# A change to a kernel

A Trainium2 kernel in Tile for eight cores. Each change is traced through the code before it is run; then its result is given, and at the end why.

## The inputs

From the reference program:

~~~python
D_MODEL = 2048
BATCH = 1
SEQ = 512
DEPTH = 1
GRID_W = 64
CTX_LEN = 256
N_HEADS = 16
QK_NOPE = 128
QK_ROPE = 64
V_DIM = 128
Q_LORA = 512
KV_LORA = 512
ROPE_THETA = 10000.0
N_FOURIER_GROUPS = 4
FOURIER_GROUP_DIM = 256
FOURIER_DIM = N_FOURIER_GROUPS * FOURIER_GROUP_DIM
KV_END = KV_LORA + QK_ROPE
IN_SPLITS = (KV_LORA, KV_END, KV_END + Q_LORA, KV_END + Q_LORA + FOURIER_DIM,
             KV_END + Q_LORA + FOURIER_DIM + D_MODEL)
IN_DIM = KV_END + Q_LORA + FOURIER_DIM + 2 * D_MODEL
PEER_HEADS = 8
N_KEYS = 128
N_EXPERTS = N_KEYS * N_KEYS
PEER_KEY_DIM = 256
PEER_HALF = PEER_KEY_DIM // 2
PEER_TOPK = 16
Q_BLOCK = 128
TOKEN_BLOCK = 128
DEEPNORM_ALPHA = (2.0 * DEPTH) ** 0.25
DEEPNORM_BETA = (8.0 * DEPTH) ** -0.25
EPS = 1e-6
kernel_name = 'hybrid_mla_fnet_peer_dit_block'
_drawn_inputs = setup_float32
def setup_float32(seed: int = 0) -> dict:
    key = jax.random.key(0)
    ks = jax.random.split(key, 24)
    L, D = DEPTH, D_MODEL
    def nrm(k, shape, s):
        return jax.random.normal(k, shape, jnp.float32) * s
    return {
        'x': nrm(ks[0], (BATCH, SEQ, D), 1.0),
        'c': nrm(ks[1], (BATCH, D), 1.0),
        'ctx': nrm(ks[2], (BATCH, CTX_LEN, D), 1.0),
        'c_ctx': nrm(ks[3], (D,), 1.0),
        'w_mod': nrm(ks[4], (L, D, 6 * D), 0.5 * D ** -0.5),
        'b_mod': nrm(ks[5], (L, 6 * D), 0.01),
        'w_in': nrm(ks[6], (L, D, IN_DIM), D ** -0.5),
        'b_in': nrm(ks[7], (L, IN_DIM), 0.01),
        'q_norm_g': 1.0 + nrm(ks[8], (L, Q_LORA), 0.01),
        'w_uq': nrm(ks[9], (L, Q_LORA, N_HEADS * (QK_NOPE + QK_ROPE)), Q_LORA ** -0.5),
        'kv_norm_g': 1.0 + nrm(ks[10], (L, KV_LORA), 0.01),
        'w_ukv': nrm(ks[11], (L, KV_LORA, N_HEADS * (QK_NOPE + V_DIM)), KV_LORA ** -0.5),
        'w_o_mla': nrm(ks[12], (L, N_HEADS * V_DIM, D), (N_HEADS * V_DIM) ** -0.5),
        'w_fourier': nrm(ks[13], (L, FOURIER_DIM, D), FOURIER_DIM ** -0.5),
        'w_out': nrm(ks[14], (L, D, D), DEEPNORM_BETA * D ** -0.5),
        'ln1_g': 1.0 + nrm(ks[15], (L, D), 0.01),
        'ln1_b': nrm(ks[16], (L, D), 0.01),
        'peer_wq': nrm(ks[17], (L, D, PEER_HEADS * PEER_KEY_DIM), D ** -0.5),
        'peer_keys': nrm(ks[18], (L, PEER_HEADS, 2, N_KEYS, PEER_HALF), PEER_HALF ** -0.5),
        'peer_u': nrm(ks[19], (L, N_EXPERTS, D), D ** -0.5),
        'peer_v': nrm(ks[20], (L, N_EXPERTS, D), DEEPNORM_BETA * PEER_HEADS ** -0.5),
        'ln2_g': 1.0 + nrm(ks[21], (L, D), 0.01),
        'ln2_b': nrm(ks[22], (L, D), 0.01),
    }
def setup_float32(seed=0):
    import zlib
    import numpy as np
    out = dict(_drawn_inputs(seed))
    spreads = {}
    factors = {'ctx': 8.0,
     'c_ctx': 6.689,
     'b_mod': 8.0,
     'b_in': 8.0,
     'q_norm_g': 8.0,
     'w_uq': 8.0,
     'kv_norm_g': 8.0,
     'ln1_g': 29.01,
     'ln1_b': 30.325,
     'ln2_g': 30.124,
     'ln2_b': 31.216,
     'peer_wq': 8.0,
     'peer_keys': 8.0,
     'peer_u': 8.0,
     'peer_v': 8.0}
    for name, (base, spread) in spreads.items():
        noise = np.random.default_rng([zlib.crc32(name.encode()), seed]).standard_normal(out[name].shape)
        drawn = base * np.exp(spread * noise) if base else spread * noise
        out[name] = __import__('jax').numpy.asarray(drawn.astype(out[name].dtype))
    for name, factor in factors.items():
        out[name] = (out[name] * factor).astype(out[name].dtype)
    return out
def setup_inputs():
    return {k: jnp.asarray(v).astype(jnp.bfloat16) for k, v in setup_float32(0).items()}
~~~

## The kernel

This version passes the check below. Parts that the changes do not touch are left out, as marked.

~~~python
import math
import numpy as np
import concourse.bass as bass
import concourse.tile as tile
from concourse import mybir
F32 = mybir.dt.float32
F16 = mybir.dt.float16
BF = mybir.dt.bfloat16
I32 = mybir.dt.int32
U32 = mybir.dt.uint32
AF = mybir.ActivationFunctionType
ALU = mybir.AluOpType
AX = mybir.AxisListType
RG = [list(range(8))]
ALL = ("core_a", "core_b", "hbm")
EPS = 1e-6
ALPHA = 2.0 ** 0.25
KB = 1024
def input_shard_spec():
    return {
        "w_uq": (None, None, ALL),
        "w_ukv": (None, None, ALL),
        "w_o_mla": (None, None, ALL),
        "w_fourier": (None, None, ALL),
        "peer_wq": (None, None, ALL),
        "peer_keys": (None, ALL, None, None, None),
        "peer_u": (None, ALL, None),
        "peer_v": (None, ALL, None),
    }
def _tables():
# ... lines 31 to 35 left out
    sel = np.zeros((64, 5, 128), np.float16)
    sel4 = np.zeros((64, 4), np.float32)
    row = np.arange(64)
    rk = (row % 16) // 2
# ... lines 40 to 47 left out
    t["iota"] = np.broadcast_to(np.arange(128, dtype=np.float16), (128, 128)).copy()
    row = np.repeat(np.arange(8, dtype=np.float32), 64)
    col = np.tile(np.arange(64, dtype=np.float32), 8)
    inv = (10000.0 ** (-np.arange(0, 32, 2, dtype=np.float32) / 32)).astype(np.float32)
    ang = np.concatenate([row[:, None] * inv, col[:, None] * inv], -1)
    cos, sin = np.cos(ang), np.sin(ang)
    idx = (p % 64) // 2
    t["ropeq"] = np.stack([cos.T[idx], sin.T[idx]], 1).astype(np.float32)
    kr = np.zeros((8, 128, 2, 96), np.float32)
    kr[:, :, 0, 64:] = 1.0
    for r in range(8):
        tok = (np.arange(4)[:, None] * 128 + r * 16 + np.arange(16)[None, :]).reshape(-1)
        kr[r, :, 0, 0:64] = cos[tok].T[idx]
        kr[r, :, 1, 0:64] = sin[tok].T[idx]
    t["ropek"] = kr
    rot = np.zeros((64, 2, 128), np.float32)
    for q in range(128):
        m = q % 64
        rot[m, 0, q] = 1.0
        rot[m ^ 1, 1, q] = -1.0 if m % 2 == 0 else 1.0
    t["rotc"] = rot
    n = np.arange(512)
    ph = 2 * np.pi * (np.outer(n, n) % 512) / 512
    c, s = np.cos(ph) / math.sqrt(512), np.sin(ph) / math.sqrt(512)
    cs = np.zeros((2, 128, 4, 512), np.float16)
    for h in range(2):
        sl = slice(h * 256, h * 256 + 256)
        full = np.concatenate([c[:, sl], -s[:, sl]], 1)
        cs[h] = full.reshape(4, 128, 512).transpose(1, 0, 2)
    t["dfts"] = cs
    n = np.arange(256)
    ph = 2 * np.pi * (np.outer(n, n) % 256) / 256
    cc = np.concatenate([np.cos(ph) / 16, np.sin(ph) / 16], 1)
    t["dftc"] = cc.reshape(2, 128, 512).transpose(1, 0, 2).astype(np.float16).copy()
    return t
LIFE = {
    "wKV": (18432, 0, 1.1), "wQ": (16384, 0, 1.3), "ropek": (768, 0, 1.2), "rotc": (1024, 0, 1.2), "wmod1": (16384, 0, 0), "xo": (4096, 0, 0), "xn": (8192, 0, 0.3), "hx32": (6144, 0.4, 0.5),
    "hxp": (6144, 0.4, 1.3), "hxs": (2048, 0.4, 1.2), "bC1": (2176, 0, 1.3), "lok": (1536, 1.1, 1.2), "krl": (384, 1.1, 1.2), "krs": (384, 1.1, 1.2),
    "krt": (768, 1.15, 1.2), "xsk": (1536, 1.1, 1.2), "sqk": (1536, 1.1, 1.2), "xgk": (1536, 1.1, 1.2), "loq": (1024, 1.3, 2), "xsq": (1024, 1.3, 2),
    "sqq": (1024, 1.3, 2), "xgq": (1024, 1.3, 2), "hxA": (16384, 0.6, 4.94),
    "wG": (24576, 0, 4.94),
    "ltsk": (1728, 1.15, 2.2), "ltsq": (1024, 1.3, 2.2), "latk": (13824, 1.15, 3.9), "latq": (8192, 1.3, 3),
    "dftc": (2048, 0, 2.5), "dfts": (4096, 0, 2.5), "fsb": (2048, 2, 2.5), "acs": (4096, 2, 2.5), "ysb": (1024, 2.4, 2.9),
    "yall": (8192, 2.4, 5.3), "gates": (4096, 4, 5.5), "wuq": (3072, 0, 3), "wukv": (4096, 0, 3.1), "ropeq": (4096, 0, 3),
    "ropew": (2048, 0.3, 3), "qT": (2048, 3, 4.9), "kT": (3072, 3, 4.9), "qr": (1024, 3, 4.9), "qa": (2048, 3, 5.5),
    "qb": (2048, 3, 5.5), "vsb": (4096, 3, 4.9), "pT0": (8192, 4, 4.9), "pT1": (8192, 4, 4.9), "pe0": (1536, 4, 4.9),
    "pe1": (1536, 4, 4.9), "pe2": (1536, 4, 4.9), "osb0": (1024, 4, 5), "osb1": (1024, 4.8, 5), "oall0": (8192, 4.5, 5.4),
    "oall1": (8192, 4.9, 5.4), "wo": (8192, 2, 5.4), "wf": (4096, 2, 5.3), "wmod2": (32768, 1.4, 4.55), "bmod2": (2048, 1.4, 4.55),
    "m2s": (4096, 4, 4.9), "csl2": (1024, 0, 4.9), "m2all": (4096, 4, 5.3), "m2hl": (4096, 4.55, 5.3), "sel": (1280, 2, 5.3), "g1b": (4096, 4, 8.2), "g2c": (1024, 4, 12),
    "wout0": (16384, 4.6, 7), "wout1": (16384, 4.6, 7), "wout2": (16384, 4.95, 7), "wout3": (16384, 4.95, 7), "xr": (2048, 2, 8.2),
    "us0": (4096, 4.6, 8.9), "us1": (4096, 4.6, 8.9), "us2": (4096, 4.6, 8.9), "us3": (4096, 4.6, 8.9), "us4": (4096, 4.95, 8.9), "us5": (4096, 4.95, 8.9), "us6": (4096, 4.95, 8.9), "us7": (4096, 4.95, 8.9), "mg": (2048, 5.3, 6.5),
    "mall": (2048, 5.3, 7), "lnrow": (4096, 2, 8.5), "lnc": (1024, 2, 12), "y1": (4096, 6.5, 8.6), "x1": (4096, 8.2, 9.7),
# ... lines 100 to 107 left out
}
LIFE["krT"] = (1536, 3.9, 4.9)
LIFE["ma"] = (2048, 5, 5.5)
for _e in range(16):
# ... lines 112 to 137 left out
def kernel(tc, ins, outs):
    nc = tc.nc
    out = outs[0]
    tabs = {k: nc.inline_tensor(v, name="tab_" + k) for k, v in _tables().items()}
    ET = mybir.EngineType
    with tc.sbuf_pool(name="big", bufs=1) as big, tc.sbuf_pool(name="sm", bufs=1) as sm, \
            tc.psum_pool(name="ps", bufs=8) as psp:
        with tc.manual_schedule(engines={ET.PE, ET.Activation, ET.DVE, ET.SP}):
            _body(tc, nc, ins, out, tabs, big, sm, psp)
def _body(tc, nc, ins, out, tabs, big, sm, psp):
    V, S, G, PE, DQ = nc.vector, nc.scalar, nc.gpsimd, nc.tensor, nc.sync
    offs = _place(195 * KB)
    seq = {}
    sync = mybir.DependencyInfo(mybir.DependencyClass.Sync, mybir.DependencyReason.DATA)
    def bc(ap, shape):
        return ap.to_broadcast(shape)
    def gather(dst, src, pat, kind="repeat", stream=None):
        with tc.collective(replica_groups=RG, shared_outs=[dst], sems=1, stream=stream) as cc:
            (recv,) = cc.sems
            inc = cc.remote_dma_broadcast_einops(dst, src, remote_sem=recv, **{kind: pat})
            cc.wait_inc(recv, inc, acquire=[dst])
    def T(shape, dt, name, bufs=1):
        key = name
        if bufs > 1 and name + "0" in offs:
            n = seq.get(name, 0)
            seq[name] = n + 1
            key = name + str(n % bufs)
        if key in offs:
            return big.tile(shape, dt, offset=offs[key], name=key, tag=key)
        return sm.tile(shape, dt, name=name, tag=name, bufs=bufs)
    def PS(shape, dt=F32):
        n = 1
        for d in shape[1:]:
            n *= d
        full = 512 if dt == F32 else 1024
        assert n <= full
        t = psp.tile([128, full], dt, name="ps", tag="ps")
        v = t[0:shape[0], 0:n]
        if len(shape) == 3:
            v = v.rearrange("p (a b) -> p a b", a=shape[1])
        elif len(shape) == 4:
            v = v.rearrange("p (a b c) -> p a b c", a=shape[1], b=shape[2])
        return v
    bigs = []
    def D(o, i, after=None, lim=3):
        d = DQ.dma_start(o, i)
        if after is not None:
            tc.add_manual_dep(d.ins, after.ins.name, sync, reason="prefetch gate")
        if len(bigs) >= lim:
            tc.add_manual_dep(d.ins, bigs[-lim].ins.name, sync, reason="prefetch depth")
        bigs.append(d)
        return d
    fillq = []
    def fill(n):
        while n > 0 and fillq:
            try:
                next(fillq[0])
                n -= 1
            except StopIteration:
                fillq.pop(0)
    pid_a = nc.scalar.partition_id()
    xo = T([96, 2048], BF, "xo")
    for a in range(4):
        S.dma_start(xo[a * 16:(a + 1) * 16, :], ins["x"][0, bass.ds(pid_a * 16 + a * 128, 16), :])
    S.dma_start(xo[64:96, :], ins["ctx"][0, bass.ds(pid_a * 32, 32), :])
    wmod1 = T([128, 16, 512], BF, "wmod1")
    wmv = ins["w_mod"][0].rearrange("(k p) n -> p k n", p=128)
    for q in range(4):
        S.dma_start(wmod1[:, q * 4:q * 4 + 4, :], wmv[:, q * 4:q * 4 + 4, bass.ds(pid_a * 512, 512)])
    c2 = T([32, 128], BF, "c2")
    DQ.dma_start(c2[0:16, :], ins["c"][0].rearrange("(k p) -> k p", p=128))
    DQ.dma_start(c2[16:32, :], ins["c_ctx"].rearrange("(k p) -> k p", p=128))
    ident = T([128, 128], F32, "ident")
    DQ.dma_start(ident[:], tabs["ident"][:])
    gkv = T([8, 128], BF, "gkv")
    DQ.dma_start(gkv[0:4, :], ins["kv_norm_g"][0].rearrange("(k p) -> k p", p=128))
    DQ.dma_start(gkv[4:8, :], ins["q_norm_g"][0].rearrange("(k p) -> k p", p=128))
    bC1 = T([1, 1088], BF, "bC1")
    DQ.dma_start(bC1[:], ins["b_in"][0:1, 0:1088])
    pid = nc.sync.partition_id()
    grp = pid // 2
    half = pid % 2
    bmod1 = T([1, 512], BF, "bmod1")
    DQ.dma_start(bmod1[:], ins["b_mod"][0:1, bass.ds(pid * 512, 512)])
    ropek = T([128, 2, 96], F32, "ropek")
    DQ.dma_start(ropek[:], tabs["ropek"][bass.ds(pid, 1)].rearrange("o p a b -> (o p) a b"))
    rotc = T([64, 2, 128], F32, "rotc")
    DQ.dma_start(rotc[:], tabs["rotc"][:])
    wKV = T([128, 16, 576], BF, "wKV")
    wQ = T([128, 16, 512], BF, "wQ")
    winv = ins["w_in"][0].rearrange("(k p) n -> p k n", p=128)
    def loadKV(q, after=None):
        D(wKV[:, q * 4:q * 4 + 4, :], winv[:, q * 4:q * 4 + 4, 0:576], after=after)
    loadKV(0)
    identb = T([128, 128], BF, "identb")
    identh = T([128, 128], F16, "identh")
    ones = T([1, 512], F16, "ones")
    V.memset(ones[:], 1.0)
    nhalf = T([128, 1], F32, "nhalf")
    V.memset(nhalf[:], -0.5)
    zrow = T([1, 512], F16, "zrow")
    V.memset(zrow[:], 0.0)
    ones32 = T([128, 128], F32, "ones32")
    G.memset(ones32[:], 1.0)
    def rstd_of(dst, src, n, scale=1.0, tag="rs"):
        t = T([128, 1], F32, tag + "_t")
        V.tensor_scalar(out=t[0:n], in0=src, scalar1=scale, scalar2=EPS, op0=ALU.mult, op1=ALU.add)
        G.tensor_tensor(out=dst, in0=t[0:n], in1=nhalf[0:n], op=ALU.pow)
    th = T([32, 128], F32, "th")
    S.activation(th[:], c2[:], AF.Tanh, scale=0.5)
    V.tensor_scalar(out=th[:], in0=th[:], scalar1=0.5, scalar2=0.5, op0=ALU.mult, op1=ALU.add)
    V.tensor_tensor(out=th[:], in0=th[:], in1=c2[:], op=ALU.mult)
    cps = PS([128, 32])
    PE.transpose(cps, th[:], ident[0:32, 0:32])
    csl = T([128, 16, 4], F16, "csl")
    V.tensor_copy(csl[:, :, 0:2], cps.rearrange("p (c k) -> p k c", c=2))
    V.tensor_tensor(out=csl[:, :, 2:4], in0=cps.rearrange("p (c k) -> p k c", c=2), in1=csl[:, :, 0:2], op=ALU.subtract)
    csl2 = T([128, 16, 32], F16, "csl2")
    G.memset(csl2[:], 0.0)
    V.tensor_copy(csl2[:, :, 0], csl[:, :, 0])
    V.tensor_copy(csl2[:, :, 1], csl[:, :, 2])
    brh2 = T([1, 32], F16, "brh2")
    V.memset(brh2[:], 0.0)
# ... lines 261 to 268 left out
        V.bn_stats(out=st[:, q, :], in_=xo[:, q * 512:(q + 1) * 512])
    mv1 = T([96, 2], F32, "mv1")
    V.bn_aggr(out=mv1[:], in_=st[:])
# ... lines 272 to 276 left out
        V.tensor_scalar(out=xn[:, sl], in0=xo[:, sl], scalar1=mv1[:, 0:1], scalar2=rs1[:], op0=ALU.subtract, op1=ALU.mult)
# ... lines 278 to 285 left out
    def xnt(b4):
        tp = PS([128, 4, 96])
        for j in range(4):
            k = b4 * 4 + j
            PE.transpose(tp[:, j, :], xn[:, k * 128:(k + 1) * 128], ident[0:96, 0:96])
        tps.append(tp)
# ... lines 292 to 303 left out
    V.tensor_tensor(out=m1c[:].rearrange("p c j -> p j c"), in0=mps[:, :, 0:2], in1=m1l[:], op=ALU.add)
# ... lines 305 to 312 left out
        loadKV(q, after=m1i if q == 1 else None)
# ... lines 314 to 320 left out
    def loadG(j, base):
        for q in range(2):
            D(wG[:, q * 8:q * 8 + 8, j * 256:(j + 1) * 256], winv[:, q * 8:q * 8 + 8, bass.ds(base, 256)])
    loadG(0, grp * 256 + 1088)
    wuq = T([128, 4, 384], BF, "wuq")
    D(wuq[:], ins["w_uq"][0].rearrange("(k p) n -> p k n", p=128))
# ... lines 327 to 330 left out
    dfts = T([128, 4, 512], F16, "dfts")
    D(dfts[:], tabs["dfts"][bass.ds(half, 1)].rearrange("o p a b -> (o p) a b"))
    ropeq = T([128, 2, 512], F32, "ropeq")
    D(ropeq[:], tabs["ropeq"][:])
    loadG(1, pid * 256 + 2112)
    loadG(2, pid * 256 + 4160)
    pk = [PS([128, 2, 192]), PS([128, 2, 192])]
    pkr = PS([64, 192])
    for t in pk:
        PE.matmul(t.rearrange("p a b -> p (a b)"), lhsT=ones[:, 0:128], rhs=zrow[:, 0:384], start=True, stop=False)
    PE.matmul(pkr, lhsT=ones[:, 0:64], rhs=zrow[:, 0:192], start=True, stop=False)
    for j in range(4):
        PE.matmul(pk[j // 2][:, j % 2, 0:96], lhsT=bC1[:, j * 128:(j + 1) * 128], rhs=ones[:, 0:96], start=False, stop=False)
    PE.matmul(pkr[:, 0:96], lhsT=bC1[:, 512:576], rhs=ones[:, 0:96], start=False, stop=False)
    PE.transpose(mt2, m1all[:], ident[0:64, 0:64])
    modc = T([128, 2, 2, 16], F32, "modc")
    for c in range(2):
        mv = mt2.rearrange("p (q r c j) -> p q r c j", q=2, r=4, c=2)
        V.tensor_copy(modc[:, c, 0, :].rearrange("p (r j) -> p r j", r=4), mv[:, 0, :, c, :])
        V.tensor_scalar(out=modc[:, c, 1, :].rearrange("p (r j) -> p r j", r=4), in0=mv[:, 1, :, c, :],
                        scalar1=1.0, scalar2=None, op0=ALU.add)
    hx32 = T([128, 16, 96], F32, "hx32")
    hxp = T([128, 16, 192], F16, "hxp")
    hxs = T([128, 16, 64], F16, "hxs")
    for b4 in range(4):
        ks = slice(b4 * 4, b4 * 4 + 4)
        for (c, lo, hi) in ((0, 0, 64), (1, 64, 96)):
            n = hi - lo
            V.tensor_tensor(out=hx32[:, ks, lo:hi], in0=tps[b4][:, :, lo:hi],
                            in1=bc(modc[:, c, 1, ks].unsqueeze(2), [128, 4, n]), op=ALU.mult)
            V.tensor_tensor(out=hx32[:, ks, lo:hi], in0=hx32[:, ks, lo:hi],
                            in1=bc(modc[:, c, 0, ks].unsqueeze(2), [128, 4, n]), op=ALU.add)
        S.copy(hxp[:, ks, 0:96], hx32[:, ks, :])
        G.tensor_tensor(out=hxp[:, ks, 96:192], in0=hx32[:, ks, :], in1=hxp[:, ks, 0:96], op=ALU.subtract)
        S.copy(hxs[:, ks, :], hxp[:, ks, 0:64])
    hxA = T([128, 8, 16, 64], F16, "hxA")
    gather(hxA[:], hxs[:], "R p k t -> S p R k t", stream="x")
    def rms(xs, sq, n, tag):
        pss = PS([128, n])
        for j in range(4):
            PE.matmul(pss, lhsT=ones32[:], rhs=sq[:, j, :], start=(j == 0), stop=(j == 3))
        t = T([128, n], F32, tag + "_t")
        V.tensor_scalar(out=t[:], in0=pss, scalar1=1.0 / 512, scalar2=EPS, op0=ALU.mult, op1=ALU.add)
        rr = T([128, n], F32, tag + "_r")
        G.tensor_tensor(out=rr[:], in0=t[:], in1=bc(nhalf[:], [128, n]), op=ALU.pow)
        return rr
    for k in range(16):
        for j in range(4):
            PE.matmul(pk[j // 2][:, j % 2, :], lhsT=wKV[:, k, j * 128:(j + 1) * 128], rhs=hxp[:, k, :], start=False, stop=(k == 15 and j % 2 == 1))
        PE.matmul(pkr, lhsT=wKV[:, k, 512:576], rhs=hxp[:, k, :], start=False, stop=(k == 15))
    lok = T([128, 4, 96], F32, "lok")
    xsk = T([128, 4, 96], F32, "xsk")
    sqk = T([128, 4, 96], F32, "sqk")
    xgk = T([128, 4, 96], F32, "xgk")
    krl = T([64, 96], F32, "krl")
    krs = T([64, 96], F32, "krs")
    for b in range(2):
        js = slice(b * 2, b * 2 + 2)
        S.copy(lok[:, js, :], pk[b][:, :, 96:192])
        V.tensor_tensor(out=xsk[:, js, :], in0=pk[b][:, :, 0:96], in1=lok[:, js, :], op=ALU.add)
        S.activation(sqk[:, js, :], xsk[:, js, :], AF.Square)
    S.copy(krl[:], pkr[:, 96:192])
    V.tensor_tensor(out=krs[:], in0=pkr[:, 0:96], in1=krl[:], op=ALU.add)
    V.tensor_tensor(out=xgk[:], in0=xsk[:], in1=bc(gcol[:, 0:4].unsqueeze(2), [128, 4, 96]), op=ALU.mult)
    pq = PS([128, 4, 128])
    PE.matmul(pq.rearrange("p a b -> p (a b)"), lhsT=ones[:, 0:128], rhs=zrow[:], start=True, stop=False)
    for j in range(4):
        PE.matmul(pq[:, j, 0:64], lhsT=bC1[:, 576 + j * 128:704 + j * 128], rhs=ones[:, 0:64], start=False, stop=False)
    def c1q(ks):
        for k in ks:
            for j in range(4):
                PE.matmul(pq[:, j, :].rearrange("p (z t) -> p z t", z=2), lhsT=wQ[:, k, j * 128:(j + 1) * 128],
                          rhs=hxp[:, k, :].rearrange("p (z t) -> p z t", z=2)[:, :, 0:64], start=False, stop=(k == 15 and j == 3))
    c1q(range(6))
    rrk = rms(xsk, sqk, 96, "rk")
    pab = PS([128, 2, 96])
    for z in range(2):
        PE.matmul(pab[:, z, :], lhsT=rotc[:, z, :], rhs=krs[:], start=True, stop=True)
    ltsk = T([128, 864], F16, "ltsk")
    krt = T([128, 2, 96], F32, "krt")
    V.tensor_tensor(out=krt[:], in0=pab, in1=ropek[:], op=ALU.mult)
    V.tensor_tensor(out=ltsk[:, 384:480], in0=krt[:, 0, :], in1=krt[:, 1, :], op=ALU.add)
    V.tensor_tensor(out=xgk[:], in0=xgk[:], in1=bc(rrk[:].unsqueeze(1), [128, 4, 96]), op=ALU.mult)
    S.copy(ltsk[:, 0:384].rearrange("p (a b) -> p a b", a=4), xgk[:])
    V.tensor_tensor(out=ltsk[:, 480:864].rearrange("p (a b) -> p a b", a=4), in0=xgk[:],
                    in1=ltsk[:, 0:384].rearrange("p (a b) -> p a b", a=4), op=ALU.subtract)
    latk = T([128, 8, 864], F16, "latk")
    gather(latk[:], ltsk[:], "R p a -> S p R a", stream="l")
    c1q(range(6, 16))
    loq = T([128, 4, 64], F32, "loq")
    xsq = T([128, 4, 64], F32, "xsq")
    sqq = T([128, 4, 64], F32, "sqq")
    xgq = T([128, 4, 64], F32, "xgq")
    S.copy(loq[:], pq[:, :, 64:128])
    V.tensor_tensor(out=xsq[:], in0=pq[:, :, 0:64], in1=loq[:], op=ALU.add)
    S.activation(sqq[:], xsq[:], AF.Square)
    V.tensor_tensor(out=xgq[:], in0=xsq[:], in1=bc(gcol[:, 4:8].unsqueeze(2), [128, 4, 64]), op=ALU.mult)
    wmod2 = T([128, 16, 1024], BF, "wmod2")
    for q in range(8):
        D(wmod2[:, q * 2:q * 2 + 2, :], wmv[:, q * 2:q * 2 + 2, bass.ds(pid * 1024 + 4096, 1024)])
    bmod2 = T([1, 1024], BF, "bmod2")
    DQ.dma_start(bmod2[:], ins["b_mod"][0:1, bass.ds(pid * 1024 + 4096, 1024)])
    hnat = lambda ap: ap.rearrange("p r (a i) -> p a r i", a=4)
    fsb = T([128, 2, 512], F16, "fsb")
    def fproj(ct):
        ps = PS([128, 4, 8, 16])
        PE.matmul(ps.rearrange("p a r i -> p (a r i)"), lhsT=bG[:, ct * 128:ct * 128 + 128], rhs=ones[:], start=True, stop=False)
        for k in range(16):
            PE.matmul(ps, lhsT=wG[:, k, ct * 128:ct * 128 + 128], rhs=hnat(hxA[:, :, k, :]), start=False, stop=(k == 15))
        V.tensor_copy(fsb[:, ct, :], ps.rearrange("p a r i -> p (a r i)"))
    fproj(0)
    rrq = rms(xsq, sqq, 64, "rq")
    V.tensor_tensor(out=xgq[:], in0=xgq[:], in1=bc(rrq[:].unsqueeze(1), [128, 4, 64]), op=ALU.mult)
    ltsq = T([128, 2, 256], F16, "ltsq")
    S.copy(ltsq[:, 0, :].rearrange("p (a b) -> p a b", a=4), xgq[:])
    V.tensor_tensor(out=ltsq[:, 1, :].rearrange("p (a b) -> p a b", a=4), in0=xgq[:], in1=ltsq[:, 0, :].rearrange("p (a b) -> p a b", a=4), op=ALU.subtract)
    latq = T([128, 8, 512], F16, "latq")
    gather(latq[:], ltsq[:].rearrange("p a b -> p (a b)"), "R p a -> S p R a", stream="q")
    wo = T([128, 16, 256], BF, "wo")
    wf = T([128, 8, 256], BF, "wf")
    sel = T([64, 5, 128], F16, "sel")
    sel4 = T([64, 4], F32, "sel4")
    xr = T([128, 1024], BF, "xr")
# ... lines 454 to 479 left out
        for ct in range(2):
# ... lines 481 to 493 left out
    def gate_gen(gt):
        ps = PS([128, 4, 8, 16])
        PE.matmul(ps.rearrange("p a r i -> p (a r i)"), lhsT=bG[:, 256 + gt * 128:384 + gt * 128], rhs=ones[:], start=True, stop=False)
        for k in range(16):
            PE.matmul(ps, lhsT=wG[:, k, 256 + gt * 128:384 + gt * 128], rhs=hnat(hxA[:, :, k, :]), start=False, stop=(k == 15))
            if k % 4 == 3 and k < 15:
                yield
        S.activation(gates[:, gt, :], ps.rearrange("p a r i -> p (a r i)"), AF.Tanh, scale=0.5)
        yield
    m2all = T([64, 1024], F32, "m2all")
# ... lines 504 to 506 left out
        m2s = T([128, 1024], F32, "m2s")
# ... lines 508 to 529 left out
        V.tensor_scalar(out=sc2c[:].rearrange("p (r j) -> p r j", r=2), in0=ps[:, :, 2:4].rearrange("p j r -> p r j"), scalar1=1.0, scalar2=None, op0=ALU.add)
        m2hl = T([64, 2, 1024], F16, "m2hl")
        G.tensor_copy(m2hl[:, 0, :], m2all[:])
        G.tensor_tensor(out=m2hl[:, 1, :], in0=m2all[:], in1=m2hl[:, 0, :], op=ALU.subtract)
# ... lines 534 to 549 left out
    def issue_u(e):
        us[e] = T([128, 2048], BF, "us", bufs=8)
        D(us[e][:], uv[:, e, :])
    uengine = [0]
    def u_gen(e):
        ut = T([128, 16, 128], BF, "uT%d" % e)
        uT[e] = ut
        for q in range(2):
            tp = PS([128, 8, 128], BF)
            for j in range(8):
                k = q * 8 + j
                PE.transpose(tp[:, j, :], us[e][:, k * 128:(k + 1) * 128], identb[:])
            (V.tensor_copy if uengine[0] and q else S.copy)(ut[:, q * 8:(q + 1) * 8, :], tp)
            if q == 1 and e + 8 < 16:
                issue_u(e + 8)
            yield
    ropew = T([128, 4, 2, 128], BF, "ropew")
    for h in range(2):
        src = wuq[:, :, h * 192 + 128:h * 192 + 192]
        V.tensor_copy(ropew[:, :, 0, h * 64:(h + 1) * 64], src)
        sv = src.rearrange("p k (a b) -> p k a b", b=2)
        dv = ropew[:, :, 1, h * 64:(h + 1) * 64].rearrange("p k (a b) -> p k a b", b=2)
        V.tensor_scalar(out=dv[:, :, :, 0], in0=sv[:, :, :, 1], scalar1=-1.0, scalar2=None, op0=ALU.mult)
        V.tensor_copy(dv[:, :, :, 1], sv[:, :, :, 0])
    qT = T([128, 2, 512], F16, "qT")
    kT = T([128, 2, 768], F16, "kT")
    vsb = T([96, 8, 256], F16, "vsb")
    qr = T([128, 512], F16, "qr")
    def kproj(h, hf):
        ps = PS([128, 4, 96])
        n = 0
        for c in range(4):
            for hl in range(2):
                PE.matmul(ps, lhsT=wukv[:, c, h * 256:h * 256 + 128], rhs=latk[:, hf * 4:hf * 4 + 4, hl * 480 + c * 96:hl * 480 + (c + 1) * 96],
                          start=(n == 0), stop=(n == 7))
                n += 1
        V.tensor_copy(kT[:, h, hf * 384:(hf + 1) * 384].rearrange("p (a b) -> p a b", a=4), ps)
    def vproj(r):
        ps = PS([96, 2, 128])
        for c in range(4):
            PE.matmul(ps, lhsT=latk[:, r, c * 96:(c + 1) * 96],
                      rhs=wukv[:, c, :].rearrange("p (h d) -> p h d", h=2)[:, :, 128:256], start=(c == 0), stop=(c == 3))
        (S.copy if r % 2 else V.tensor_copy)(vsb[:, r, :].rearrange("p (h d) -> p h d", h=2), ps)
    def qproj(lhs):
        ps = PS([128, 4, 8, 16])
        n = 0
        for c in range(4):
            for hl in range(2):
                PE.matmul(ps, lhsT=lhs(c), rhs=hnat(latq[:, :, hl * 256 + c * 64:hl * 256 + (c + 1) * 64]), start=(n == 0), stop=(n == 7))
                n += 1
        return ps.rearrange("p a r i -> p (a r i)")
    for h in range(2):
        for hf in range(2):
            kproj(h, hf)
    S.copy(qT[:, 0, :], qproj(lambda c: wuq[:, c, 0:128]))
    qa = T([128, 512], F32, "qa")
    qb = T([128, 512], F32, "qb")
    pa = qproj(lambda c: ropew[:, c, 0, :])
    V.tensor_tensor(out=qa[:], in0=pa, in1=ropeq[:, 0, :], op=ALU.mult)
    pb = qproj(lambda c: ropew[:, c, 1, :])
    V.tensor_tensor(out=qb[:], in0=pb, in1=ropeq[:, 1, :], op=ALU.mult)
    V.tensor_tensor(out=qr[:], in0=qa[:], in1=qb[:], op=ALU.add)
    S.copy(qT[:, 1, :], qproj(lambda c: wuq[:, c, 192:320]))
    for r in range(8):
        vproj(r)
    krT = T([128, 8, 96], F16, "krT")
    G.tensor_copy(krT[:], latk[:, :, 384:480])
    g1b = T([128, 1024], F32, "g1b")
    g2c = T([128, 256], F32, "g2c")
    fillq.extend([gate_gen(0), mod2_gen(), gate_gen(1), gate_gen(2), bcast2_gen(), gate_gen(3)])
    SC = 192.0 ** -0.5
# ... lines 621 to 624 left out
    def scores(u):
        h, qt = u // 4, u % 4
        qs = slice(qt * 128, (qt + 1) * 128)
        hs = slice(h * 64, h * 64 + 64)
        s2 = [PS([128, 384]), PS([128, 384])]
        mx = T([128, 2], F32, "mx", bufs=3)
        for hf in range(2):
            PE.matmul(s2[hf], lhsT=qT[:, h, qs], rhs=kT[:, h, hf * 384:(hf + 1) * 384], start=True, stop=False)
            PE.matmul(s2[hf].rearrange("p (a b) -> p a b", a=4), lhsT=qr[hs, qs], rhs=krT[hs, hf * 4:hf * 4 + 4, :], start=False, stop=True)
            V.reduce_max(out=mx[:, hf:hf + 1], in_=s2[hf], axis=AX.X)
        nb = T([128, 1], F32, "nb", bufs=3)
        V.tensor_scalar(out=nb[:], in0=mx[:, 0:1], scalar1=mx[:, 1:2], scalar2=-SC, op0=ALU.max, op1=ALU.mult)
        pe = T([128, 768], F16, "pe", bufs=3)
        es = T([128, 2], F32, "es", bufs=3)
        for hf in range(2):
            S.activation(pe[:, hf * 384:(hf + 1) * 384], s2[hf], AF.Exp, scale=SC, bias=nb[:], accum_out=es[:, hf:hf + 1])
        st_[u] = (pe, es)
    def finish(u):
        h, qt = u // 4, u % 4
        qs = slice(qt * 128, (qt + 1) * 128)
        pe, es = st_[u]
        ri = T([128, 1], F32, "ri", bufs=3)
        V.tensor_tensor(out=ri[:], in0=es[:, 0:1], in1=es[:, 1:2], op=ALU.add)
        V.reciprocal(out=ri[:], in_=ri[:])
        V.tensor_scalar(out=pe[:], in0=pe[:], scalar1=ri[:], scalar2=None, op0=ALU.mult)
        tp = PS([96, 8, 128], F16)
        for r in range(8):
            PE.transpose(tp[:, r, :], pe[:, r * 96:(r + 1) * 96], identh[:])
        V.tensor_copy(pT[h][:, :, qs], tp)
    def pv(h):
        ps = PS([128, 512])
        for r in range(8):
            PE.matmul(ps, lhsT=vsb[:, r, h * 128:(h + 1) * 128], rhs=pT[h][:, r, :], start=(r == 0), stop=(r == 7))
        S.copy(osb[h][:], ps)
        gather(oall[h][:], osb[h][:], "R p b -> S p R b", stream="o%d" % h)
    wout = []
    wov = ins["w_out"][0].rearrange("(k p) n -> p k n", p=128)
    def load_wout(q):
        t = T([128, 4, 2048], BF, "wout%d" % q)
        for k in range(4):
            D(t[:, k:k + 1, :], wov[:, q * 4 + k:q * 4 + k + 1, :])
        wout.append(t)
# ... lines 667 to 688 left out
    py = [PS([128, 512]), PS([128, 512])]
# ... lines 690 to 692 left out
    for ct in range(2):
        for g in range(8):
            PE.matmul(py[ct], lhsT=wo[:, g * 2, ct * 128:(ct + 1) * 128], rhs=oall[0][:, g, :], start=(g == 0), stop=False)
    for ct in range(2):
# ... lines 697 to 699 left out
        V.scalar_tensor_tensor(out=mb[ct][:], in0=gates[:, 2 + ct, :], scalar=1.0, in1=pyb[ct].rearrange("p a b -> p (a b)"), op0=ALU.add, op1=ALU.mult)
    for ct in range(2):
# ... lines 702 to 704 left out
        V.scalar_tensor_tensor(out=ma[:], in0=gates[:, ct, :], scalar=1.0, in1=py[ct], op0=ALU.add, op1=ALU.mult)
        V.tensor_tensor(out=mg[:, :, ct, :].rearrange("p s (a i) -> p a s i", a=4), in0=ma[:].rearrange("p (a s i) -> p a s i", a=4, s=8),
                        in1=mb[ct][:].rearrange("p (a s i) -> p a s i", a=4, s=8), op=ALU.add)
# ... lines 708 to 732 left out
        V.bn_aggr(out=sm2[:], in_=sst[:])
        V.scalar_tensor_tensor(out=sm2[:, 1:2], in0=sm2[:, 0:1], scalar=sm2[:, 0:1], in1=sm2[:, 1:2], op0=ALU.mult, op1=ALU.add)
        fill(f)
        pp = PS([128, 2])
        PE.matmul(pp, lhsT=pr[:], rhs=sm2[:], start=True, stop=True)
# ... lines 738 to 740 left out
        V.scalar_tensor_tensor(out=nv[:], in0=mm[:, 0:1], scalar=mm[:, 0:1], in1=mm[:, 1:2], op0=ALU.mult, op1=ALU.subtract)
# ... lines 742 to 750 left out
        V.tensor_tensor(out=y1[:, sl], in0=pw[n], in1=g1b[:, sl], op=ALU.mult)
        V.scalar_tensor_tensor(out=y1[:, sl], in0=xr[:, sl], scalar=ALPHA, in1=y1[:, sl], op0=ALU.mult, op1=ALU.add)
        V.bn_stats(out=sst1[:, n, :], in_=y1[:, sl])
# ... lines 754 to 774 left out
    def hfk(k):
        return hnat(hfq[(k // 4) % 2][:, :, (k // 8) * 4 + k % 4, :])
    KORD = [0, 1, 2, 3, 8, 9, 10, 11, 4, 5, 6, 7, 12, 13, 14, 15]
# ... lines 778 to 781 left out
    def load_v(q):
        t = T([128, 4, 2048], BF, "v%d" % q)
        for k in range(4):
            D(t[:, k:k + 1, :], vv[:, q * 4 + k:q * 4 + k + 1, :])
        vt.append(t)
# ... lines 787 to 804 left out
    def act(e):
        ps = PS([128, 4, 8, 16])
        for k in range(16):
            PE.matmul(ps, lhsT=uT[e][:, k, :], rhs=hfk(k), start=(k == 0), stop=(k == 15))
        S.activation(cf[:, e, :], ps.rearrange("p a r i -> p (a r i)"), AF.Gelu)
# ... lines 810 to 819 left out
    NEG = -3.0e38
# ... lines 821 to 845 left out
    V.tensor_scalar(out=xf[:, 0], in0=xf[:, 0], scalar1=128.0, scalar2=None, op0=ALU.mult)
# ... lines 847 to 859 left out
        V.max(out=top[:, tt, 0:8], in_=cand[:, 0, tt, :])
    for tt in range(4):
        wk = T([128, 54], F32, "wk2", bufs=4)
        V.match_replace(out=wk[:], in_to_replace=top[:, tt, 0:8], in_values=cand[:, 0, tt, :], imm_value=NEG)
        V.max(out=top[:, tt, 8:16], in_=wk[:])
    ex = T([128, 4, 16], F32, "ex")
    V.tensor_tensor(out=ex[:], in0=top[:], in1=bc(top[:, :, 0:1], [128, 4, 16]), op=ALU.subtract)
# ... lines 867 to 870 left out
        V.tensor_tensor(out=eq[:], in0=bc(cand[:, 0, tt, :].unsqueeze(1), [128, 16, 54]), in1=bc(top[:, tt, :].unsqueeze(2), [128, 16, 54]), op=ALU.is_equal)
# ... lines 872 to 877 left out
    V.tensor_reduce(out=es4[:], in_=ex[:], op=ALU.add, axis=AX.X)
    V.reciprocal(out=es4[:], in_=es4[:])
    V.tensor_tensor(out=idw[:, 1], in0=ex[:], in1=bc(es4[:].unsqueeze(2), [128, 4, 16]), op=ALU.mult)
# ... lines 881 to 894 left out
    V.tensor_scalar(out=ii[:], in0=ii[:], scalar1=7, scalar2=None, op0=ALU.arith_shift_right)
# ... lines 896 to 898 left out
    V.scalar_tensor_tensor(out=i2f[:], in0=i1f[:], scalar=-128.0, in1=ird[:, 0, :], op0=ALU.mult, op1=ALU.add)
    Ws = T([128, 8, 16, 64], F16, "Ws")
    def onehot(t4):
        ps = PS([128, 4, 128])
        for j in range(4):
            t = t4 * 4 + j
            A_ = T([128, 128], F16, "ohA", bufs=16)
            V.tensor_scalar(out=A_[:], in0=iota[:], scalar1=i1f[:, t:t + 1], scalar2=ird[:, 1, t:t + 1], op0=ALU.is_equal, op1=ALU.mult)
            B_ = T([128, 128], F16, "ohB", bufs=16)
            V.tensor_scalar(out=B_[:], in0=iota[:], scalar1=i2f[:, t:t + 1], scalar2=None, op0=ALU.is_equal)
            PE.matmul(ps[:, j, :], lhsT=B_[:], rhs=A_[:], start=True, stop=True)
        S.copy(Ws[:].rearrange("p s x t -> p t (s x)")[:, t4 * 4:t4 * 4 + 4, :], ps)
# ... lines 911 to 924 left out
        V.tensor_tensor(out=cv, in0=cv, in1=hnat(Wr[:, :, e, :]), op=ALU.mult)
    z_ = T([128, 4, 256], F16, "z")
    def reduce_cols(po, tt, cbs, stream):
        ocs = [z_[cb * 16:(cb + 1) * 16, tt, :] for cb in cbs]
        ics = [po[:, cb * 256:(cb + 1) * 256] for cb in cbs]
        with tc.collective(replica_groups=RG, shared_outs=ocs, shared_ins=ics, sems=1, stream=stream) as cc:
            (recv,) = cc.sems
            inc = 0
            for o, i in zip(ocs, ics):
                inc += cc.remote_dma_broadcast_einops(o, i, remote_sem=recv, reduce="R (S i) d -> S i d", op=ALU.add)
            cc.wait_inc(recv, inc, acquire=ocs, acquire_for_writing=ics)
    def finalize(tt):
        y2 = T([128, 256], F32, "y2", bufs=2)
        V.tensor_tensor(out=y2[:], in0=z_[:, tt, :], in1=g2c[:], op=ALU.mult)
        V.scalar_tensor_tensor(out=y2[:], in0=x1c[:, tt, :], scalar=ALPHA, in1=y2[:], op0=ALU.mult, op1=ALU.add)
        lnorm(y2, y2, pair8, 1, 2)
        V.tensor_tensor(out=y2[:], in0=y2[:], in1=lnc[:, 0, :], op=ALU.mult)
        ob = T([128, 256], BF, "ob", bufs=2)
        V.tensor_tensor(out=ob[:], in0=y2[:], in1=lnc[:, 1, :], op=ALU.add)
# ... lines 944 to 976 left out
~~~

## The check

Each version is built for the chip and then run in the instruction-level simulator with its race detector on. The run must end, and the outputs must be finite and agree with the reference within bounds. A version can fail by a data race, a semaphore race, a deadlock, NaN or inf, wrong values, a read of memory that it has not written, or a refusal by the build. The simulator fills memory that was never written with NaN and refuses most reads of bytes that still belong to an earlier tile. Tile gives a tile its slot at its first write; tiles of one tag take their slots in the order in which the code first writes them, while other ready work may be reordered; a deadlock over slots is found when the kernel is built.

## Change 1, to the kernel above

~~~diff
--- before.py
+++ after.py
@@ -60,9 +60,9 @@
         kr[r, :, 0, 0:64] = cos[tok].T[idx]
         kr[r, :, 1, 0:64] = sin[tok].T[idx]
     t["ropek"] = kr
-    rot = np.zeros((64, 2, 128), np.float32)
+    rot = np.zeros((128, 2, 128), np.float32)
     for q in range(128):
-        m = q % 64
+        m = 64 + q % 64
         rot[m, 0, q] = 1.0
         rot[m ^ 1, 1, q] = -1.0 if m % 2 == 0 else 1.0
     t["rotc"] = rot
@@ -89,11 +89,11 @@
     "ltsk": (1728, 1.15, 2.2), "ltsq": (1024, 1.3, 2.2), "latk": (13824, 1.15, 3.9), "latq": (8192, 1.3, 3),
     "dftc": (2048, 0, 2.5), "dfts": (4096, 0, 2.5), "fsb": (2048, 2, 2.5), "acs": (4096, 2, 2.5), "ysb": (1024, 2.4, 2.9),
     "yall": (8192, 2.4, 5.3), "gates": (4096, 4, 5.5), "wuq": (3072, 0, 3), "wukv": (4096, 0, 3.1), "ropeq": (4096, 0, 3),
-    "ropew": (2048, 0.3, 3), "qT": (2048, 3, 4.9), "kT": (3072, 3, 4.9), "qr": (1024, 3, 4.9), "qa": (2048, 3, 5.5),
+    "ropew": (2048, 0.3, 3), "qT": (2048, 3, 4.9), "kT": (3072, 3, 4.9), "qr": (2048, 3, 4.9), "qa": (2048, 3, 5.5),
     "qb": (2048, 3, 5.5), "vsb": (4096, 3, 4.9), "pT0": (8192, 4, 4.9), "pT1": (8192, 4, 4.9), "pe0": (1536, 4, 4.9),
     "pe1": (1536, 4, 4.9), "pe2": (1536, 4, 4.9), "osb0": (1024, 4, 5), "osb1": (1024, 4.8, 5), "oall0": (8192, 4.5, 5.4),
     "oall1": (8192, 4.9, 5.4), "wo": (8192, 2, 5.4), "wf": (4096, 2, 5.3), "wmod2": (32768, 1.4, 4.55), "bmod2": (2048, 1.4, 4.55),
-    "m2s": (4096, 4, 4.9), "csl2": (1024, 0, 4.9), "m2all": (4096, 4, 5.3), "m2hl": (4096, 4.55, 5.3), "sel": (1280, 2, 5.3), "g1b": (4096, 4, 8.2), "g2c": (1024, 4, 12),
+    "m2s": (4096, 4, 4.55), "csl2": (1024, 0, 4.55), "m2all": (4096, 4, 5.3), "m2hl": (4096, 4.55, 5.3), "sel": (1280, 2, 5.3), "g1b": (4096, 4, 8.2), "g2c": (1024, 4, 12),
     "wout0": (16384, 4.6, 7), "wout1": (16384, 4.6, 7), "wout2": (16384, 4.95, 7), "wout3": (16384, 4.95, 7), "xr": (2048, 2, 8.2),
     "us0": (4096, 4.6, 8.9), "us1": (4096, 4.6, 8.9), "us2": (4096, 4.6, 8.9), "us3": (4096, 4.6, 8.9), "us4": (4096, 4.95, 8.9), "us5": (4096, 4.95, 8.9), "us6": (4096, 4.95, 8.9), "us7": (4096, 4.95, 8.9), "mg": (2048, 5.3, 6.5),
     "mall": (2048, 5.3, 7), "lnrow": (4096, 2, 8.5), "lnc": (1024, 2, 12), "y1": (4096, 6.5, 8.6), "x1": (4096, 8.2, 9.7),
@@ -196,32 +196,34 @@
             except StopIteration:
                 fillq.pop(0)
     pid_a = nc.scalar.partition_id()
-    xo = T([96, 2048], BF, "xo")
-    for a in range(4):
-        S.dma_start(xo[a * 16:(a + 1) * 16, :], ins["x"][0, bass.ds(pid_a * 16 + a * 128, 16), :])
-    S.dma_start(xo[64:96, :], ins["ctx"][0, bass.ds(pid_a * 32, 32), :])
     wmod1 = T([128, 16, 512], BF, "wmod1")
     wmv = ins["w_mod"][0].rearrange("(k p) n -> p k n", p=128)
-    for q in range(4):
+    def loadM1(q):
         S.dma_start(wmod1[:, q * 4:q * 4 + 4, :], wmv[:, q * 4:q * 4 + 4, bass.ds(pid_a * 512, 512)])
+    loadM1(0)
+    loadM1(1)
     c2 = T([32, 128], BF, "c2")
     DQ.dma_start(c2[0:16, :], ins["c"][0].rearrange("(k p) -> k p", p=128))
     DQ.dma_start(c2[16:32, :], ins["c_ctx"].rearrange("(k p) -> k p", p=128))
     ident = T([128, 128], F32, "ident")
     DQ.dma_start(ident[:], tabs["ident"][:])
+    pid = nc.sync.partition_id()
+    grp = pid // 2
+    half = pid % 2
+    xo = T([96, 2048], BF, "xo")
+    DQ.dma_start(xo[0:64, :].rearrange("(a i) d -> a i d", a=4),
+                 ins["x"][0].rearrange("(a r i) d -> r a i d", a=4, r=8)[bass.ds(pid, 1)].rearrange("o a i d -> (o a) i d"))
+    DQ.dma_start(xo[64:96, :], ins["ctx"][0, bass.ds(pid * 32, 32), :])
     gkv = T([8, 128], BF, "gkv")
     DQ.dma_start(gkv[0:4, :], ins["kv_norm_g"][0].rearrange("(k p) -> k p", p=128))
     DQ.dma_start(gkv[4:8, :], ins["q_norm_g"][0].rearrange("(k p) -> k p", p=128))
     bC1 = T([1, 1088], BF, "bC1")
     DQ.dma_start(bC1[:], ins["b_in"][0:1, 0:1088])
-    pid = nc.sync.partition_id()
-    grp = pid // 2
-    half = pid % 2
     bmod1 = T([1, 512], BF, "bmod1")
     DQ.dma_start(bmod1[:], ins["b_mod"][0:1, bass.ds(pid * 512, 512)])
     ropek = T([128, 2, 96], F32, "ropek")
     DQ.dma_start(ropek[:], tabs["ropek"][bass.ds(pid, 1)].rearrange("o p a b -> (o p) a b"))
-    rotc = T([64, 2, 128], F32, "rotc")
+    rotc = T([128, 2, 128], F32, "rotc")
     DQ.dma_start(rotc[:], tabs["rotc"][:])
     wKV = T([128, 16, 576], BF, "wKV")
     wQ = T([128, 16, 512], BF, "wQ")
@@ -245,6 +247,8 @@
         G.tensor_tensor(out=dst, in0=t[0:n], in1=nhalf[0:n], op=ALU.pow)
     th = T([32, 128], F32, "th")
     S.activation(th[:], c2[:], AF.Tanh, scale=0.5)
+    loadM1(2)
+    loadM1(3)
     V.tensor_scalar(out=th[:], in0=th[:], scalar1=0.5, scalar2=0.5, op0=ALU.mult, op1=ALU.add)
     V.tensor_tensor(out=th[:], in0=th[:], in1=c2[:], op=ALU.mult)
     cps = PS([128, 32])
@@ -335,13 +339,13 @@
     loadG(1, pid * 256 + 2112)
     loadG(2, pid * 256 + 4160)
     pk = [PS([128, 2, 192]), PS([128, 2, 192])]
-    pkr = PS([64, 192])
+    pkr = PS([128, 192])
     for t in pk:
         PE.matmul(t.rearrange("p a b -> p (a b)"), lhsT=ones[:, 0:128], rhs=zrow[:, 0:384], start=True, stop=False)
-    PE.matmul(pkr, lhsT=ones[:, 0:64], rhs=zrow[:, 0:192], start=True, stop=False)
+    PE.matmul(pkr, lhsT=ones[:, 0:128], rhs=zrow[:, 0:192], start=True, stop=False)
     for j in range(4):
         PE.matmul(pk[j // 2][:, j % 2, 0:96], lhsT=bC1[:, j * 128:(j + 1) * 128], rhs=ones[:, 0:96], start=False, stop=False)
-    PE.matmul(pkr[:, 0:96], lhsT=bC1[:, 512:576], rhs=ones[:, 0:96], start=False, stop=False)
+    PE.matmul(pkr[:, 0:96], lhsT=bC1[:, 448:576], rhs=ones[:, 0:96], start=False, stop=False)
     PE.transpose(mt2, m1all[:], ident[0:64, 0:64])
     modc = T([128, 2, 2, 16], F32, "modc")
     for c in range(2):
@@ -365,25 +369,29 @@
         S.copy(hxs[:, ks, :], hxp[:, ks, 0:64])
     hxA = T([128, 8, 16, 64], F16, "hxA")
     gather(hxA[:], hxs[:], "R p k t -> S p R k t", stream="x")
-    def rms(xs, sq, n, tag):
-        pss = PS([128, n])
+    def rms_a(sq, n, tag):
+        pss = PS([n, 1])
         for j in range(4):
-            PE.matmul(pss, lhsT=ones32[:], rhs=sq[:, j, :], start=(j == 0), stop=(j == 3))
-        t = T([128, n], F32, tag + "_t")
-        V.tensor_scalar(out=t[:], in0=pss, scalar1=1.0 / 512, scalar2=EPS, op0=ALU.mult, op1=ALU.add)
-        rr = T([128, n], F32, tag + "_r")
-        G.tensor_tensor(out=rr[:], in0=t[:], in1=bc(nhalf[:], [128, n]), op=ALU.pow)
-        return rr
+            PE.matmul(pss, lhsT=sq[:, j, :], rhs=ones32[:, 0:1], start=(j == 0), stop=(j == 3))
+        rr = T([n, 1], F32, tag + "_r")
+        rstd_of(rr[:], pss, n, 1.0 / 512, tag=tag)
+        dg = T([n, n], F32, tag + "_d")
+        V.tensor_scalar(out=dg[:], in0=ident[0:n, 0:n], scalar1=rr[:], scalar2=None, op0=ALU.mult)
+        return dg
+    def rms_b(dg, n):
+        prr = PS([128, n])
+        PE.matmul(prr, lhsT=ones32[0:n, :], rhs=dg[:], start=True, stop=True)
+        return prr
     for k in range(16):
         for j in range(4):
             PE.matmul(pk[j // 2][:, j % 2, :], lhsT=wKV[:, k, j * 128:(j + 1) * 128], rhs=hxp[:, k, :], start=False, stop=(k == 15 and j % 2 == 1))
-        PE.matmul(pkr, lhsT=wKV[:, k, 512:576], rhs=hxp[:, k, :], start=False, stop=(k == 15))
+        PE.matmul(pkr, lhsT=wKV[:, k, 448:576], rhs=hxp[:, k, :], start=False, stop=(k == 15))
     lok = T([128, 4, 96], F32, "lok")
     xsk = T([128, 4, 96], F32, "xsk")
     sqk = T([128, 4, 96], F32, "sqk")
     xgk = T([128, 4, 96], F32, "xgk")
-    krl = T([64, 96], F32, "krl")
-    krs = T([64, 96], F32, "krs")
+    krl = T([128, 96], F32, "krl")
+    krs = T([128, 96], F32, "krs")
     for b in range(2):
         js = slice(b * 2, b * 2 + 2)
         S.copy(lok[:, js, :], pk[b][:, :, 96:192])
@@ -401,8 +409,8 @@
             for j in range(4):
                 PE.matmul(pq[:, j, :].rearrange("p (z t) -> p z t", z=2), lhsT=wQ[:, k, j * 128:(j + 1) * 128],
                           rhs=hxp[:, k, :].rearrange("p (z t) -> p z t", z=2)[:, :, 0:64], start=False, stop=(k == 15 and j == 3))
-    c1q(range(6))
-    rrk = rms(xsk, sqk, 96, "rk")
+    c1q(range(4))
+    dgk = rms_a(sqk, 96, "rk")
     pab = PS([128, 2, 96])
     for z in range(2):
         PE.matmul(pab[:, z, :], lhsT=rotc[:, z, :], rhs=krs[:], start=True, stop=True)
@@ -410,13 +418,15 @@
     krt = T([128, 2, 96], F32, "krt")
     V.tensor_tensor(out=krt[:], in0=pab, in1=ropek[:], op=ALU.mult)
     V.tensor_tensor(out=ltsk[:, 384:480], in0=krt[:, 0, :], in1=krt[:, 1, :], op=ALU.add)
-    V.tensor_tensor(out=xgk[:], in0=xgk[:], in1=bc(rrk[:].unsqueeze(1), [128, 4, 96]), op=ALU.mult)
+    c1q(range(4, 12))
+    rrk = rms_b(dgk, 96)
+    V.tensor_tensor(out=xgk[:], in0=xgk[:], in1=bc(rrk.unsqueeze(1), [128, 4, 96]), op=ALU.mult)
     S.copy(ltsk[:, 0:384].rearrange("p (a b) -> p a b", a=4), xgk[:])
     V.tensor_tensor(out=ltsk[:, 480:864].rearrange("p (a b) -> p a b", a=4), in0=xgk[:],
                     in1=ltsk[:, 0:384].rearrange("p (a b) -> p a b", a=4), op=ALU.subtract)
     latk = T([128, 8, 864], F16, "latk")
     gather(latk[:], ltsk[:], "R p a -> S p R a", stream="l")
-    c1q(range(6, 16))
+    c1q(range(12, 16))
     loq = T([128, 4, 64], F32, "loq")
     xsq = T([128, 4, 64], F32, "xsq")
     sqq = T([128, 4, 64], F32, "sqq")
@@ -431,16 +441,20 @@
     bmod2 = T([1, 1024], BF, "bmod2")
     DQ.dma_start(bmod2[:], ins["b_mod"][0:1, bass.ds(pid * 1024 + 4096, 1024)])
     hnat = lambda ap: ap.rearrange("p r (a i) -> p a r i", a=4)
+    dgq = None
     fsb = T([128, 2, 512], F16, "fsb")
-    def fproj(ct):
+    def fproj(ct, mid=False):
+        nonlocal dgq
         ps = PS([128, 4, 8, 16])
         PE.matmul(ps.rearrange("p a r i -> p (a r i)"), lhsT=bG[:, ct * 128:ct * 128 + 128], rhs=ones[:], start=True, stop=False)
         for k in range(16):
+            if mid and k == 5:
+                dgq = rms_a(sqq, 64, "rq")
             PE.matmul(ps, lhsT=wG[:, k, ct * 128:ct * 128 + 128], rhs=hnat(hxA[:, :, k, :]), start=False, stop=(k == 15))
         V.tensor_copy(fsb[:, ct, :], ps.rearrange("p a r i -> p (a r i)"))
-    fproj(0)
-    rrq = rms(xsq, sqq, 64, "rq")
-    V.tensor_tensor(out=xgq[:], in0=xgq[:], in1=bc(rrq[:].unsqueeze(1), [128, 4, 64]), op=ALU.mult)
+    fproj(0, True)
+    rrq = rms_b(dgq, 64)
+    V.tensor_tensor(out=xgq[:], in0=xgq[:], in1=bc(rrq.unsqueeze(1), [128, 4, 64]), op=ALU.mult)
     ltsq = T([128, 2, 256], F16, "ltsq")
     S.copy(ltsq[:, 0, :].rearrange("p (a b) -> p a b", a=4), xgq[:])
     V.tensor_tensor(out=ltsq[:, 1, :].rearrange("p (a b) -> p a b", a=4), in0=xgq[:], in1=ltsq[:, 0, :].rearrange("p (a b) -> p a b", a=4), op=ALU.subtract)
@@ -574,7 +588,8 @@
     qT = T([128, 2, 512], F16, "qT")
     kT = T([128, 2, 768], F16, "kT")
     vsb = T([96, 8, 256], F16, "vsb")
-    qr = T([128, 512], F16, "qr")
+    qr = T([128, 2, 512], F16, "qr")
+    G.memset(qr[:], 0.0)
     def kproj(h, hf):
         ps = PS([128, 4, 96])
         n = 0
@@ -608,7 +623,9 @@
     V.tensor_tensor(out=qa[:], in0=pa, in1=ropeq[:, 0, :], op=ALU.mult)
     pb = qproj(lambda c: ropew[:, c, 1, :])
     V.tensor_tensor(out=qb[:], in0=pb, in1=ropeq[:, 1, :], op=ALU.mult)
-    V.tensor_tensor(out=qr[:], in0=qa[:], in1=qb[:], op=ALU.add)
+    for h in range(2):
+        hs = slice(h * 64, h * 64 + 64)
+        V.tensor_tensor(out=qr[hs, h, :], in0=qa[hs, :], in1=qb[hs, :], op=ALU.add)
     S.copy(qT[:, 1, :], qproj(lambda c: wuq[:, c, 192:320]))
     for r in range(8):
         vproj(r)
@@ -625,12 +642,11 @@
     def scores(u):
         h, qt = u // 4, u % 4
         qs = slice(qt * 128, (qt + 1) * 128)
-        hs = slice(h * 64, h * 64 + 64)
         s2 = [PS([128, 384]), PS([128, 384])]
         mx = T([128, 2], F32, "mx", bufs=3)
         for hf in range(2):
             PE.matmul(s2[hf], lhsT=qT[:, h, qs], rhs=kT[:, h, hf * 384:(hf + 1) * 384], start=True, stop=False)
-            PE.matmul(s2[hf].rearrange("p (a b) -> p a b", a=4), lhsT=qr[hs, qs], rhs=krT[hs, hf * 4:hf * 4 + 4, :], start=False, stop=True)
+            PE.matmul(s2[hf].rearrange("p (a b) -> p a b", a=4), lhsT=qr[:, h, qs], rhs=krT[:, hf * 4:hf * 4 + 4, :], start=False, stop=True)
             V.reduce_max(out=mx[:, hf:hf + 1], in_=s2[hf], axis=AX.X)
         nb = T([128, 1], F32, "nb", bufs=3)
         V.tensor_scalar(out=nb[:], in0=mx[:, 0:1], scalar1=mx[:, 1:2], scalar2=-SC, op0=ALU.max, op1=ALU.mult)
~~~

### Trace

1. Hunks, in order.
   - `rot` grows to 128 rows, with nonzeros in rows 64..127.
   - LIFE: `qr` 1024→2048 bytes; `m2s` and `csl2` end at 4.55.
   - `xo` moves to the SP queue, four x loads becoming one; `wmod1` is split by `loadM1`; `pid` moves up; `rotc` gets 128 rows.
   - `loadM1(2)` and `loadM1(3)` follow the tanh.
   - `pkr` becomes [128,192], with weight and bias columns 448:576.
   - `rms` becomes `rms_a` plus `rms_b` (tags rk_t, rk_r, rk_d and the rq set; two PSUM tiles each).
   - `krl` and `krs` get 128 rows.
   - The `c1q` split is 4/8/4.
   - `fproj` takes `mid`.
   - `qr` is [128,2,512], zeroed on GpSimd and written per head; `scores` contracts over 128 rows.

2. Rope key path. For q=0, m=64: `rot[64,0,0]=1`, and m even gives `rot[65,1,0]=-1`. For q=127, m=127 gives `rot[126,1,127]=1`. All indices stay in 64..127. `lhsT=wKV[:, k, 448:576]` puts columns 512:576 in output rows 64..127, and `bC1[:, 448:576]` matches. `bC1` holds 1088 columns, so the slice is inside. Rows 0..63 of `krs` hold latent columns 448..511, which are written and finite, and they meet zero rows of `rotc`. The result equals the old one. `rotc` needs 2·128·4 = 1024 bytes per partition, the size LIFE already names; `krl` and `krs` keep 384.

3. Does `pkr` start clean on all rows? `lhsT=ones[:, 0:128], rhs=zrow[:, 0:192], start=True` covers 128 rows and 192 columns. The Trainium skill, on PSUM, says the first matmul clears the bank's written bits for the quadrants it writes; all four are written. The later matmuls have `start=False`. The accumulation is sound.

4. `rms_a`, n=96. The matmul takes `sq[:, j, :]` [128,96] stationary and `ones32[:, 0:1]` moving, giving [96,1] with start at j=0 and stop at j=3. Each row is one token's sum of squares, as before. `rstd_of` reads PSUM on VectorE into SBUF `t`, and GpSimd takes `pow` from SBUF only, so GpSimd never meets PSUM. Both operands are `[0:96]` and rr is [96,1]. `dg` scales row i of the identity by rr[i].

5. `rms_b`: `ones32[0:n, :]` [96,128] against `dg` [96,96] gives [128,96], with column t equal to rr[t] on every row. The multiply of `xgk` then has one SBUF and one PSUM input. Is that legal? The skill allows VectorE one PSUM tensor input, and this is one. The q case uses n=64 the same way. Tag sizes fall: rk_t and rk_r go from 384 bytes to 4, and rk_d adds 384, so the small pool does not grow on this account.

6. Can the engines block each other? VectorE order: t, then dg (waits for GpSimd pow), then krt (waits for pab), ltsk, then xgk (waits for prr). PE order: pss, pab, c1q 4..11, prr (waits for dg), c1q 12..15. Pow needs only t; pab needs only krs and rotc; prr needs dg. No arrow runs backward. `c1q` covers 0-3, 4-11, 12-15, each k once, and k=15 carries the stop. Live banks here are pq, pss, pab and prr beside draining pk and pkr, at most seven of eight.

7. `fproj(0, True)`: at k=5, `dgq = rms_a(sqq, 64, "rq")` writes another bank, so the open group's bits are untouched. `sqq` comes from `pq`, whose last matmul is `c1q(range(12, 16))`, earlier on PE. `dgq = None` stands in `_body` before the `nonlocal`, so Python accepts it. VectorE then does t, dg and the `fsb` copy (after k=15), then the `xgq` multiply. PE gives prr after the group. No cycle.

8. Query rope. `G.memset(qr[:], 0.0)` covers both heads; then `qr[hs, h, :]` takes 64 rows each from qa and qb, whose partitions match the output. Rows of the other half are the memset's zeros. `krT[:, ...]` has 128 finite rows, because `ltsk[:, 384:480]` is written on all 128. The foreign rows add 0·finite. Size is 2·512·2 = 2048, matching LIFE. The memset precedes the adds on another engine; Tile orders a write after a write to one tile.

9. Could the early memset stall on a predecessor of its bytes? Even then PE can proceed: the qproj results leave through qa, qb and `S.copy`, and the PE read of `qr` comes in `scores`. The VectorE add waits, but no release needs that add except through later work. That leaves no loop in the printed lines.

10. `m2s` and `csl2` end at 4.55, where `wmod2` already ends and `m2hl` starts. `m2hl` is computed from `m2all`, which comes after `m2s`. Their use inside `mod2_gen` is left out, and so is `_place`, so the total cannot be formed here.

11. Queue moves. `pid` is defined before the new `xo` load and before `bmod1`; `pid_a` stays for `loadM1`. Quarters 0..3 of `wmod1` are each loaded once. The tanh ahead of quarters 2 and 3 waits only for `c2`, which is loaded from SP, so there is no loop. The new source is `(a r i)` with r=8, i=16: token a·128 + pid·16 + i, the old rows. Destination partition a·16+i also agrees.

12. Is the destination `xo[0:64, :].rearrange("(a i) d -> a i d", a=4)` legal? The skill warns that an SBUF-side DMA whose non-leading dim steps whole partitions mis-addresses on the chip, and here i steps one partition behind a. Its example, `(k p) f -> p k f`, permutes the partitions. This view keeps them in order: a steps 16 rows over i's 16, so the pair is exactly one run of 64 partitions, expressible through dim 0. Whether the lowering folds it is not printed. If it did not, partitions such as 1 would stay unwritten before `bn_stats`, a failure of kind G. This remains the open risk.

13. Weighing. Arithmetic, bank use, operand rules and engine order close on printed lines. The riskiest new access is the `xo` load; the uniform 64-partition walk is what supports it, without settling the lowering. Second comes the unseen placement. The forecast is a pass, with that DMA as the main way to lose it.

Verdict before the run: it passes the check (chance of passing: 60 in 100).

### Result

The version read memory that it had not written, or went out of bounds.

~~~text
concourse.bass_interp.WorkerFailure: Worker process crashed during simulation: 1 (exit code 1), 2 (exit code 1), 4 (exit code 1), 5 (exit code 1), 6 (exit code 1), 7 (exit code 1)
Worker 1 raised ValueError: xo_117: access pattern [[32768, 4], [1, 32768]] at element offset 0, with 2-byte elements, spans bytes [0, 65536) of each partition, counted from the tensor's first byte there, but the tensor's bytes there are [0, 4096). On trn2 a run past the end does not wrap into the next partition: it lands on whatever is allocated after the tensor in the same one. Keep the access inside the tensor, or allocate one tensor that covers the whole range
(The other workers' errors are in this exception's `raised`, and on stderr.)
~~~

## Why change 1 failed

Another version passed the same check. Against the failing version:

~~~diff
--- before.py
+++ after.py
@@ -211,8 +211,8 @@
     grp = pid // 2
     half = pid % 2
     xo = T([96, 2048], BF, "xo")
-    DQ.dma_start(xo[0:64, :].rearrange("(a i) d -> a i d", a=4),
-                 ins["x"][0].rearrange("(a r i) d -> r a i d", a=4, r=8)[bass.ds(pid, 1)].rearrange("o a i d -> (o a) i d"))
+    for a in range(4):
+        DQ.dma_start(xo[a * 16:(a + 1) * 16, :], ins["x"][0, bass.ds(pid * 16 + a * 128, 16), :])
     DQ.dma_start(xo[64:96, :], ins["ctx"][0, bass.ds(pid * 32, 32), :])
     gkv = T([8, 128], BF, "gkv")
     DQ.dma_start(gkv[0:4, :], ins["kv_norm_g"][0].rearrange("(k p) -> k p", p=128))
~~~

The fault is the destination of the new load, `xo[0:64, :].rearrange("(a i) d -> a i d", a=4)`. `xo` is [96, 2048] in 2-byte elements, so one partition row holds 4096 bytes. The view's dims are a (4, stepping 16 rows = 32768 elements), i (16, stepping 2048 elements) and d (2048, step 1). Since 16·2048 is contiguous in flat indexing, i and d merge into [1, 32768], giving the reported `[[32768, 4], [1, 32768]]`. Only dim 0 selects partitions, so the second dim runs 32768·2 = 65536 bytes inside one partition, where the tensor has 4096. The simulator refuses the access when the DMA is run.

The rule is in the message and in the Trainium skill on DMA: an SBUF-side pattern whose non-leading dim steps whole partitions takes its partition from dim 0 alone, and a run past the row's end lands on whatever follows in that partition.

The repair replaces the load with four, `xo[a * 16:(a + 1) * 16, :]`, whose only partition dim is the leading one; that cures the addressing and keeps the load on the SP queue. A chip would go wrong too: the skill page measures this form as building, running and mis-addressing on trn2, here across other tiles, with most rows of `xo` left unwritten.

The trace in hindsight. Step 12 found the deciding line and cited the deciding rule, then argued it away: "This view keeps them in order ... expressible through dim 0." Whether a single 64-partition run could express those bytes was beside the point; the pattern handed to the DMA has a leading dim of 4, and i sits behind it. The trace also leaned on the skill's `(k p) f -> p k f` being a permutation, although the stated rule covers any non-leading dim that steps whole partitions.

It left open whether the lowering would fold a and i, yet forecast a pass. The message shows what folded instead: i's step of 2048 equals d's count, so i joined d while a stayed alone as dim 0, and one partition is asked for 65536 bytes against 4096. Step 13's "uniform 64-partition walk is what supports it" therefore fails too. Step 11's "Destination partition a·16+i also agrees" holds only in flat indexing, which the hardware does not follow.

The fallback in step 12, unwritten partitions before `bn_stats`, named the right kind but not the first failure, which is the out-of-bounds access itself.

To carry over. When several DMAs into SBUF are merged through a rearranged tile view, write out the view's step and count per dim: if any dim after the first steps whole rows, the access leaves the tensor inside its partition, even when the partitions are in order.
